# A change to a kernel

A Trainium2 kernel in raw Bass. Each change is traced through the code before it is run; then its result is given, and at the end why.

## The inputs

From the reference program:

~~~python
D_MODEL = 1024
BATCH = 1
SEQ = 256
DEPTH = 2
EPS = 1e-6
D_FF = 2816
MLA_HEADS = 8
MLA_Q_LORA = 256
MLA_KV_LORA = 128
MLA_NOPE = 64
MLA_ROPE = 32
MLA_V = 64
MLA_QK = MLA_NOPE + MLA_ROPE
ROPE_BASE = 10000.0
ATTN_BLOCK = 128
GDN_HEADS = 8
GDN_DK = 64
GDN_DV = 64
GDN_CONV = 4
GDN_CHUNK = 64
GDN_QKV_W = GDN_HEADS * (2 * GDN_DK + GDN_DV)
SG_GROUPS = 8
SG_WIDTH = 2048
SG_CHUNK = 128
AB_WIDTHS = (MLA_Q_LORA, MLA_KV_LORA, MLA_ROPE, GDN_QKV_W, GDN_HEADS * GDN_DV, GDN_HEADS, GDN_HEADS)
IN_AB = sum(AB_WIDTHS)
MIX_AB = MLA_HEADS * MLA_V + GDN_HEADS * GDN_DV
kernel_name = "hybrid_mla_gdn_sgmlp_macaron"
_drawn_inputs = setup_inputs
def setup_inputs(seed: int = 0) -> dict:
    key = jax.random.key(seed)
    ks = jax.random.split(key, 24)
    ne = (DEPTH + 1) // 2
    no = DEPTH // 2
    f32 = jnp.float32
    def nrm(k, shape, fan_in):
        return jax.random.normal(k, shape, f32) * (fan_in ** -0.5)
    def gain(k, shape, sd=0.05):
        return 1.0 + sd * jax.random.normal(k, shape, f32)
    dt = jnp.exp(jax.random.uniform(ks[15], (ne, GDN_HEADS), f32, np.log(0.001), np.log(0.1)))
    return {
        "x": jax.random.normal(ks[0], (BATCH, SEQ, D_MODEL), f32),
        "positions": (jnp.arange(SEQ, dtype=jnp.int32)[None, :]
                      + jax.random.randint(ks[1], (BATCH, 1), 0, 1024, jnp.int32)),
        "norm_w": gain(ks[2], (DEPTH, 3, D_MODEL)),
        "ffn_w_gate": nrm(ks[3], (DEPTH, 2, D_MODEL, D_FF), D_MODEL),
        "ffn_w_up": nrm(ks[4], (DEPTH, 2, D_MODEL, D_FF), D_MODEL),
        "ffn_w_down": nrm(ks[5], (DEPTH, 2, D_FF, D_MODEL), D_FF),
        "ab_w_in": nrm(ks[6], (ne, D_MODEL, IN_AB), D_MODEL),
        "mla_q_norm": gain(ks[7], (ne, MLA_Q_LORA)),
        "mla_w_q_b": nrm(ks[8], (ne, MLA_Q_LORA, MLA_HEADS * MLA_QK), MLA_Q_LORA),
        "mla_kv_norm": gain(ks[9], (ne, MLA_KV_LORA)),
        "mla_w_kv_b": nrm(ks[10], (ne, MLA_KV_LORA, MLA_HEADS * (MLA_NOPE + MLA_V)), MLA_KV_LORA),
        "mla_qk_norm_q": gain(ks[11], (ne, MLA_QK)),
        "mla_qk_norm_k": gain(ks[12], (ne, MLA_QK)),
        "gdn_conv_w": nrm(ks[13], (ne, GDN_CONV, GDN_QKV_W), GDN_CONV),
        "gdn_a_log": jnp.log(jax.random.uniform(ks[14], (ne, GDN_HEADS), f32, 1.0, 16.0)),
        "gdn_dt_bias": jnp.log(jnp.expm1(dt)),
        "gdn_out_norm": gain(ks[16], (ne, GDN_DV)),
        "ab_w_out": nrm(ks[17], (ne, MIX_AB, D_MODEL), MIX_AB),
        "sg_w_in": nrm(ks[18], (no, D_MODEL, 2 * SG_WIDTH), D_MODEL),
        "sg_v_norm": gain(ks[19], (no, SG_WIDTH)),
        "sg_w_s": nrm(ks[20], (no, SG_GROUPS, SG_CHUNK, SG_CHUNK), SG_CHUNK),
        "sg_b_s": gain(ks[21], (no, SG_GROUPS, SG_CHUNK), 0.1),
        "sg_w_out": nrm(ks[22], (no, SG_WIDTH, D_MODEL), SG_WIDTH),
    }
def setup_inputs(seed=0):
    import zlib
    import numpy as np
    out = dict(_drawn_inputs(seed))
    spreads = {}
    factors = {'mla_q_norm': 8.0,
     'mla_kv_norm': 4.805,
     'mla_qk_norm_q': 8.0,
     'mla_qk_norm_k': 8.0,
     'sg_v_norm': 9.916,
     'gdn_out_norm': 7.187,
     'sg_b_s': 3.335}
    for name, (base, spread) in spreads.items():
        noise = np.random.default_rng([zlib.crc32(name.encode()), seed]).standard_normal(out[name].shape)
        drawn = base * np.exp(spread * noise) if base else spread * noise
        out[name] = __import__('jax').numpy.asarray(drawn.astype(out[name].dtype))
    for name, factor in factors.items():
        out[name] = (out[name] * factor).astype(out[name].dtype)
    return out
~~~

## The kernel

This version passes the check below. Parts that the changes do not touch are left out, as marked.

~~~python
import numpy as np
import concourse.bass as bass
from concourse import mybir
from contextlib import ExitStack
P = 128
D_MODEL, SEQ, D_FF = 1024, 256, 2816
NT = SEQ // P
KD = D_MODEL // P
KF = D_FF // P
Q_LORA, KV_LORA, NOPE, ROPE, VDIM = 256, 128, 64, 32, 64
QK = NOPE + ROPE
HALF = ROPE // 2
# ... lines 13 to 15 left out
CONV = 4
# ... lines 17 to 21 left out
AW = AB_W + 2 * HEADS
SGW, GROUPS, CG = 2048, 8, 256
EPS = 1e-6
# ... lines 25 to 30 stand in the diff
    q = p % 64
# ... lines 32 to 38 stand in the diff
    ]
    for b in LEVELS:
        up = (q // (2 * b) == i64 // (2 * b)) & ((i64 // b) % 2 == 1) & ((q // b) % 2 == 0)
        parts.append((f"level{b}", up))
    parts.append(("future", np.where(i128 <= p, 0.0, -1.0e30)))
# ... lines 44 to 46 left out
    at, where = 0, {}
# ... lines 48 to 50 left out
    return np.ascontiguousarray(np.concatenate([a.astype(np.float32) for _, a in parts], axis=1)), where
def build_trunk(nc, x, positions, norm_w, w_gate, w_up, w_down, ab_in, q_norm, w_q_b, kv_norm, w_kv_b,
# ... lines 53 to 58 left out
    ds = bass.ds
    def rows(w, k0, kt, c0, cw):
        return w[k0 * P:(k0 + kt) * P, :].rearrange("(k p) n -> p k n", p=P)[:, :, c0:c0 + cw]
    units = []
    def unit(kt, width, *pieces):
        units.append((kt, width, pieces))
        return len(units) - 1
# ... lines 66 to 77 stand in the diff
    def ab_units():
        w = ab_in[0]
        base = len(units)
        for k0 in (0, 4):
            unit(4, AW, (0, rows(w, k0, 4, 0, AB_W)), (AB_W, rows(w, k0, 4, BA0, 2 * HEADS)))
# ... lines 83 to 88 left out
        for k0 in (0, 4):
# ... lines 90 to 94 left out
        base = len(units)
# ... lines 96 to 101 left out
    u_ffn = [0] * 4
    u_ffn[0] = ffn_units(0, 0)
    u_ab = ab_units()
    u_ffn[1] = ffn_units(0, 1)
    u_ffn[2] = ffn_units(1, 0)
    u_sg = sg_units()
    u_ffn[3] = ffn_units(1, 1)
    N_UNITS = len(units)
    arrivals, per_slot = [], [0] * SLOTS
    for j, (_, _, pieces) in enumerate(units):
# ... lines 112 to 115 left out
    with ctx:
        def sb(name, shape, dt=f32):
            return ctx.enter_context(nc.sbuf_tensor(name, shape, dt))
        sems = {}
        def S(name):
            if name not in sems:
                sems[name] = ctx.enter_context(nc.semaphore(name))
            return sems[name]
        X = sb("X", [P, NT, D_MODEL])
        C = sb("C", [P, n_const])
        param_rows = sb("param_rows", [N_ROWS, P])
        param_cols = sb("param_cols", [P, N_ROWS])
        pos_rows = sb("pos_rows", [NT, 2, P])
# ... lines 129 to 135 stand in the diff
            xTh = over.enter_context(nc.sbuf_tensor("xTh", [P, KD, SEQ], f32r))
            xTl = over.enter_context(nc.sbuf_tensor("xTl", [P, KD, SEQ], f32r))
        H1 = KF * SEQ
        XT0 = 2 * H1
        R0 = XT0 + 2 * KD * SEQ
        arena = sb("arena", [P, R0 + 8544])
        def at(off, *dims):
            n = int(np.prod(dims))
            v = arena[:, off:off + n]
            if len(dims) == 2:
                v = v.rearrange("p (a b) -> p a b", b=dims[1])
            if len(dims) == 3:
                v = v.rearrange("p (a b c) -> p a b c", b=dims[1], c=dims[2])
            return v
        cursor = [0]
        def tiny(*dims):
            n = int(np.prod(dims))
            v = small[:, cursor[0]:cursor[0] + n]
            cursor[0] += n
            if len(dims) == 2:
                v = v.rearrange("p (a b) -> p a b", b=dims[1])
            if len(dims) == 3:
                v = v.rearrange("p (a b c) -> p a b c", b=dims[1], c=dims[2])
            return v
        def const(name):
            o, n = const_at[name]
            return C[:, o:o + n]
        normT = param_cols[:, 0:48].rearrange("p (s k) -> p s k", k=KD)
# ... lines 164 to 172 stand in the diff
        v_norm_row = at(R0 + 2048, SGW)
        ws_raw = at(0, GROUPS, P)
        xs = at(0, NT, D_MODEL)
        qTm, kTm = at(0, HEADS, SEQ), at(2048, HEADS, SEQ)
        tmp, k_sq = at(4096, 1536), at(0, NT, HEADS * NOPE)
        scores = at(H1, 3, P)
# ... lines 179 to 188 left out
        (gU, Dec, DecB, Lm, Am, LT, AT) = [at(1024 * i, 1024) for i in range(7)]
        kbe, kt = at(9216, 1024), at(10240, 1024)
        LoffB, M1B = at(1024, 16, P), at(3072, 16, P)
        DB, DTB = at(7168, 16, P), at(R0 + 5472, 16, P)
        kT, qT, qdT, wT = [at(XT0 + 1024 * i, PAIRS, SEQ) for i in range(4)]
        qd = at(R0, NT, 512)
# ... lines 195 to 201 stand in the diff
        qk_ss = tiny(2, NT * HEADS)
        pe_ss = tiny(NT)
        k_pe, rope_tmp = tiny(NT, ROPE), tiny(4, NT, HALF)
        q_scale, q_nscale = tiny(NT, HEADS), tiny(NT, HEADS)
        qkn_q, qkn_k, gdn_w = tiny(QK), tiny(QK), tiny(DK)
# ... lines 207 to 210 left out
        eg = tiny(4, PAIRS)
        smax, nbias, row_sum, rden = tiny(3), tiny(2), tiny(NT, HEADS), tiny(NT, HEADS)
        v_ss = tiny(4)
        B = [ctx.enter_context(nc.psum_tensor(f"B{i}", [P, 512], f32)) for i in range(8)]
        def bc(ap, shape):
# ... lines 216 to 231 stand in the diff
            def load(dst, src, name):
# ... lines 233 to 270 stand in the diff
                sp_.dma_start(out[0, t * P:(t + 1) * P, :], X[:, t, :]).then_inc(S("out_stored"), 16)
            sp_.wait_ge(S("out_stored"), 32)
        @block.gpsimd
        def _(pool):
            def load(dst, src, name):
                pool.dma_start(dst, src).then_inc(S(name), 16)
# ... lines 277 to 298 left out
            mul(qm.rearrange("p t (h d) -> p (t h) d", d=QK), qm.rearrange("p t (h d) -> p (t h) d", d=QK),
                bc(qkn_q.unsqueeze(1), [P, NT * HEADS, QK])).then_inc(S("q_weighted"), 1)
# ... lines 301 to 305 left out
            for t in range(NT):
                mul(k4[:, t, :, 0:NOPE], kv4[:, t, :, 0:NOPE], bc(k_rs[:, t, :].unsqueeze(2), [P, HEADS, NOPE])
                    ).then_inc(S("k_ready"), 1)
                mul(k4[:, t, :, NOPE:QK], bc(k_pe[:, t:t + 1, :], [P, HEADS, ROPE]),
                    bc(k_rs[:, t, :].unsqueeze(2), [P, HEADS, ROPE])).then_inc(S("k_ready"), 1)
# ... lines 311 to 347 left out
            pool.wait_ge(S("x_updated"), 8)
            load(v_norm_row, bc(sg_norm, [P, SGW]), "sg_loaded")
            pool.wait_ge(S("x_updated"), 16)
# ... lines 351 to 354 left out
            for c in range(4):
                pool.wait_ge(S("v_scaled"), c + 1)
                nc.gpsimd.tensor_tensor(V[:, :, 512 * c:512 * c + 512], V[:, :, 512 * c:512 * c + 512],
                                        bc(v_norm_row[:, 512 * c:512 * c + 512].unsqueeze(1), [P, NT, 512]),
                                        ALU.mult).then_inc(S("v_ready"), 1)
# ... lines 360 to 420 stand in the diff
                            (48, conv_w[0].rearrange("j (b p) -> (j b) p", p=P)),
                            (96, q_norm[0].rearrange("(b p) -> b p", p=P)),
                            (98, kv_norm), (99, sg_bs[0])):
                act.dma_start(param_rows[r0:r0 + src.shape[0], :], src).then_inc(S("rows_loaded"), 16)
# ... lines 425 to 429 left out
            A(param_cols[:], B[7][:, 0:N_ROWS], ACT.Copy).then_inc(S("params_ready"), 1)
            act.wait_ge(S("angles"), 1)
            A(sinT, ang, ACT.Sin).then_inc(S("sines"), 1)
            A(cosT, ang, ACT.Sin, scale=0.5).then_inc(S("sines"), 1)
# ... lines 434 to 443 left out
            act.wait_ge(S("unit_done"), b + 2)
            for t in range(NT):
                A(PM[:, t, :], B[t][:, 0:AW], ACT.Copy).then_inc(S("pm_out"), 1)
# ... lines 447 to 454 left out
            def tap(i):
                act.wait_ge(S("unit_done"), C_UNIT[i] + 1)
                if i >= 2:
                    act.wait_ge(S("nt_sums"), i - 1)
                for s in range(2):
                    A(yc[:, i % 2, s, :], B[2 + i % 2][:, 256 * s:256 * s + 256], ACT.Copy,
                      scale=convT[:, 2 * i + s, CONV - 1:CONV]).then_inc(S("tap_done"), 1)
            def conv_silu(i):
                act.wait_ge(S("conv_done"), 2 * i + 2)
                A(yc[:, i % 2, :, :], yc[:, i % 2, :, :], ACT.Silu).then_inc(S("yc_ready"), 1)
            def nt_out(i):
                act.wait_ge(S("nt_sums"), i + 1)
                A(QKVn[i // 2][:, :, 256 * (i % 2):256 * (i % 2) + 256],
                  B[5][:].rearrange("p (t c) -> p t c", t=NT), ACT.Copy).then_inc(S("nt_out"), 1)
# ... lines 469 to 472 left out
            for k in range(3):
                act.wait_ge(S("cT_sums"), 2 if k == 2 else 1)
                A(hTh[:, k, :], (B[4][:, 256 * k:256 * k + 256] if k < 2 else B[5][:, 0:256]), ACT.Copy,
                  scale=(qn_col[:, k:k + 1] if k < 2 else kvn_col)).then_inc(S("cT_hi"), 1)
# ... lines 477 to 481 left out
            act.wait_ge(S("unit_done"), B_UNIT + 1)
            for t in range(NT):
                q0, q1 = (B[6], B[7]) if t == 0 else (B[0], B[1])
                A(qm[:, t, 0:512], q0[:], ACT.Copy).then_inc(S("q_out"), 1)
                A(qm[:, t, 512:768], q1[:, 0:256], ACT.Copy).then_inc(S("q_out"), 1)
            for t in range(NT):
                act.wait_ge(*((S("kv_sums"), 1) if t == 0 else (S("unit_done"), B_UNIT + 2)))
                q0, q1 = (B[4], B[5]) if t == 0 else (B[6], B[7])
                A(kvm[:, t, 0:512], q0[:], ACT.Copy).then_inc(S("kv_out"), 1)
                A(kvm[:, t, 512:1024], q1[:], ACT.Copy).then_inc(S("kv_out"), 1)
# ... lines 492 to 512 left out
            act.wait_ge(S("unit_done"), Z_UNIT + 2)
            for t in range(NT):
                A(SZ[:, t, :], B[t][:], ACT.Silu).then_inc(S("z_out"), 1)
# ... lines 516 to 519 left out
            A(beta, PM[:, :, AB_W:AB_W + HEADS], ACT.Exp, scale=-1.0).then_inc(S("gate_exps"), 1)
            A(gc, egc, ACT.Exp, scale=-1.0).then_inc(S("gate_exps"), 1)
# ... lines 522 to 524 left out
            def qkT_out(i):
                act.wait_ge(S("qkT_sums"), i + 1)
                dst, t, g = (qTm, kTm)[i // 4], i // 2 % 2, i % 2
# ... lines 528 to 532 left out
            for h in range(HEADS):
# ... lines 534 to 543 left out
                A(pT[:, h % 2, :], B[4][:, 0:3 * P], ACT.Copy).then_inc(S("pT_out"), 1)
            act.wait_ge(S("gc_ready"), 1)
            for c in range(2):
                for odd in range(2):
                    r = slice(64 * odd, 64 * odd + 64)
                    src = B[2 + c][r, 32:48].rearrange("p (t q o) -> p t q o", t=NT, o=2)[:, :, :, odd]
                    dst = eg[r].rearrange("p (t c) q -> p t c q", c=2)[:, :, c, :]
                    A(dst, src, ACT.Exp).then_inc(S("eg_ready"), 1)
# ... lines 552 to 554 left out
            A(Dec, Dec, ACT.Exp, scale=-1.0).then_inc(S("dec_exp"), 1)
            for i in range(6):
                act.wait_ge(S("dT_sums"), i + 1)
                A((qT, kT, qdT)[i // 2][:, 2 * (i % 2):2 * (i % 2) + 2, :],
                  B[i % 2][:].rearrange("p (q n) -> p q n", n=SEQ), ACT.Copy).then_inc(S("dT_out"), 1)
# ... lines 560 to 566 left out
            for n in range(5):
                for g in range(4):
# ... lines 569 to 571 left out
                    A(M1B[:, 4 * g:4 * g + 4, :], B[(12 * n + g) % 8][:].rearrange("p (h i) -> p h i", i=P),
                      ACT.Copy).then_inc(S("m1_ready"), 1)
# ... lines 574 to 577 left out
            for n in range(4):
# ... lines 579 to 581 left out
                A(v_new[r, :], B[0][r, :], ACT.Copy).then_inc(S("v_new_ready"), 1)
                act.wait_ge(S("o_sums"), n + 1)
                A(Y[r, t, 512:1024], B[1][r, :], ACT.Copy).then_inc(S("o_out"), 1)
# ... lines 585 to 601 left out
            for c in range(4):
                act.wait_ge(S("unit_done"), b + 2 * c + 2)
                if c == 0:
                    act.wait_ge(S("rstd_ready"), 5)
# ... lines 606 to 624 left out
            for c in range(4):
                act.wait_ge(S("unit_done"), b + 8 + 2 * c + 2)
# ... lines 627 to 630 left out
                for t in range(NT):
                    A(s_buf[:, t, :], B[2 * (c % 2) + t][:], ACT.Gelu, scale=rstd[:, t:t + 1]
                      ).then_inc(S("u_gelu"), 1)
                if c == 0:
                    gate_out(3)
# ... lines 636 to 643 stand in the diff
        @block.vector
        def _(dve):
            TT, TS, STT = nc.vector.tensor_tensor, nc.vector.tensor_scalar, nc.vector.scalar_tensor_tensor
            links = [0]
            def link(ins):
                links[0] += 1
                ins.then_inc(S("dve_chain"), 1)
                dve.wait_ge(S("dve_chain"), links[0])
            def rsqrt(dst, ss, n, inv):
                a, u, y = rs_a[:, 0:n], rs_t[:, 0:n], rs_y[:, 0:n]
                link(TS(u, ss, inv, EPS, ALU.mult, ALU.add))
                TS(a, ss, -0.5 * inv, -0.5 * EPS, ALU.mult, ALU.add).then_inc(S("minus_half"), 1)
# ... lines 656 to 659 left out
                for step in range(3):
                    link(TT(u, y, y, ALU.mult))
                    link(TT(u, u, a, ALU.mult))
                    ins = STT(dst if step == 2 else y, u, 1.5, y, ALU.add, ALU.mult)
                    if step < 2:
# ... lines 665 to 735 stand in the diff
            nc.vector.tensor_copy(pos_rows[:, 1, :], pos_rows[:, 0, :].bitcast(i32)).then_inc(S("pos_float"), 1)
            dve.wait_ge(S("pos_sums"), 1)
            link(nc.vector.tensor_copy(pos_f, B[6][:, 0:NT]))
            fr = const("freq")
            link(TT(ang, bc(pos_f.unsqueeze(2), [P, NT, HALF]), bc(fr.unsqueeze(1), [P, NT, HALF]), ALU.mult))
# ... lines 741 to 749 left out
            TS(ang, ang, edge, -edge, ALU.min, ALU.max).then_inc(S("angles"), 1)
            dve.wait_ge(S("sines"), 2)
            link(TT(cosT, cosT, cosT, ALU.mult))
            TS(cosT, cosT, -2.0, 1.0, ALU.mult, ALU.add).then_inc(S("sines_ready"), 1)
# ... lines 754 to 760 left out
            dve.wait_ge(S("rstd_ready"), 2)
            for t in range(NT):
                TS(xs[:, t, :], X[:, t, :], rstd[:, t:t + 1], None, ALU.mult).then_inc(S("xs_ready"), 1)
# ... lines 764 to 775 left out
            def conv(i):
                for s in range(2):
                    dve.wait_ge(S("tap_done"), 2 * i + 2)
                    src = B[2 + i % 2][:, 256 * s:256 * s + 256]
# ... lines 780 to 788 left out
            for k in range(3):
                dve.wait_ge(S("cT_hi"), (2, 2, 3)[k])
                STT(hTl[:, k, :], (B[4][:, 256 * k:256 * k + 256] if k < 2 else B[5][:, 0:256]),
                    (qn_col[:, k:k + 1] if k < 2 else kvn_col), hTh[:, k, :].bitcast(f32),
                    ALU.mult, ALU.subtract).then_inc(S("cT_lo"), 1)
# ... lines 794 to 824 left out
            TT(r2, v[2], v[3], ALU.add).then_inc(S("q_ready"), 1)
# ... lines 826 to 830 left out
            STT(egc, sp, -1.0, sp, ALU.mult, ALU.max).then_inc(S("a_abs"), 1)
# ... lines 832 to 849 left out
            for h in range(HEADS):
                src = B[6 + h % 2][:, 0:384].rearrange("p (b n) -> p b n", n=P)
# ... lines 852 to 856 left out
                nc.vector.tensor_copy(scores[:, 2, :], src[:, 2, :]).then_inc(S("score_out"), 1)
# ... lines 858 to 860 left out
                TT(nbias, smax[:, 0:2], q_nscale[:, :, h], ALU.mult).then_inc(S("softmax_in"), 1)
# ... lines 862 to 868 left out
            for t in range(NT):
                TT(Y[:, t, 0:512].rearrange("p (h d) -> p h d", d=VDIM),
                   B[t][:].rearrange("p (h d) -> p h d", d=VDIM),
                   bc(rden[:, t, :].unsqueeze(2), [P, HEADS, VDIM]), ALU.mult).then_inc(S("y_mla"), 1)
            gf = gdec.rearrange("p t h -> p (t h)")
            TT(gU.rearrange("p (m j) -> p m j", j=64), bc(gf.unsqueeze(2), [P, M, 64]),
               bc(cumul.unsqueeze(1), [P, M, 64]), ALU.mult).then_inc(S("gu_ready"), 1)
# ... lines 876 to 882 left out
            nc.vector.tensor_copy(rs_a[:, 0:16], gcf).then_inc(S("gc_ready"), 1)
# ... lines 884 to 890 left out
            TS(Dec, Dec, 0.0, None, ALU.max).then_inc(S("dec_diff"), 1)
# ... lines 892 to 910 left out
            for src, mask, dst, clear in ((Lm, "first", DB, "d_clear"), (LT, "level1", DTB, "dt_clear")):
# ... lines 912 to 916 left out
                for r in HC:
                    TT(dst[r, :, r], eye[r, :, :], m3(gU)[r, :, :], ALU.subtract).then_inc(S("d_ready"), 1)
# ... lines 919 to 932 left out
            for n in range(3):
                for odd in range(2):
                    r, e = slice(64 * odd, 64 * odd + 64), slice(64 * odd, 64 * odd + 64)
                    decay = bc(eg[r, n, :].unsqueeze(2), [64, PAIRS, 64])
                    TT(s_dec[r, :, e], state[r, :, e], decay, ALU.mult).then_inc(S("state_decayed"), 1)
# ... lines 938 to 951 left out
            hs = head_ss.rearrange("p (t h) -> p t h", t=NT).unsqueeze(3)
            link(TT(O4, O4, bc(hs, [P, NT, HEADS, DK]), ALU.mult))
            dve.wait_ge(S("z_weighted"), 1)
            TT(Y[:, :, 512:1024], Y[:, :, 512:1024], SZ, ALU.mult).then_inc(S("y_gdn"), 1)
# ... lines 956 to 962 stand in the diff
            ffn(2)
            b = u_sg
            x_lo(XT[4], 4)
            lo(b + 3)
            row_norm(4)
            for c in range(4):
# ... lines 969 to 972 left out
                r4 = v_ss.rearrange("p (t g) -> p t g", g=2).unsqueeze(3)
                TT(v4, v4, bc(r4, [P, NT, 2, CG]), ALU.mult).then_inc(S("v_scaled"), 1)
                lo(b + 2 * c + 5)
# ... lines 976 to 990 stand in the diff
            mm, transpose = nc.tensor.matmul, nc.tensor.transpose
            def split_mm(out_ap, lh, ll, rh, rl, first, last):
                mm(out_ap, lh, rh, start=first, stop=False)
                mm(out_ap, lh, rl, start=False, stop=False)
                return mm(out_ap, ll, rh, start=False, stop=last)
# ... lines 996 to 1027 stand in the diff
                            mm(outs[n], sh[:, kk, tok], wl[:, k, cols[n]], start=False, stop=False)
                        for n in range(2):
                            last = mm(outs[n], sl[:, kk, tok], wh[:, k, cols[n]], start=False, stop=z)
                        if final and z and t == 0:
                            last.then_inc(S("tok0_done"), 1)
                    last.then_inc(S("unit_done"), 1)
            def x_transposes(xi, src, waits):
# ... lines 1035 to 1054 stand in the diff
                    def waits(t):
                        if t == 0:
                            pe.wait_ge(S("x_loaded"), 16)
                else:
# ... lines 1059 to 1089 stand in the diff
            pe.wait_ge(S("pos_float"), 1)
            transpose(B[6][:, 0:NT], pos_rows[:, 1, :], ident[0:NT, 0:NT]).then_inc(S("pos_sums"), 1)
            ffn(0)
# ... lines 1093 to 1095 left out
            x_transposes(XT[1], xs, lambda t: pe.wait_ge(S("xs_ready"), t + 1))
            for u in range(2):
                pe.wait_ge(S("xT_lo"), 8 * XT[1] + 4 * u + 4)
                gemm(b + u, (0, 1), 4 * u, KD, XS)
            def channels(i):
                j = C_UNIT[i]
                wh, wl = slot(j)
# ... lines 1103 to 1105 left out
                for s in range(2):
                    cols = slice(P * s, P * s + P)
# ... lines 1108 to 1110 left out
                last.then_inc(S("unit_done"), 1)
# ... lines 1112 to 1125 left out
            for k in range(3):
                for t in range(NT):
                    dst = B[4][:, 256 * k + P * t:256 * k + P * t + P] if k < 2 else B[5][:, P * t:P * t + P]
# ... lines 1129 to 1135 left out
            wh, wl = slot(B_UNIT)
# ... lines 1137 to 1144 left out
            last.then_inc(S("unit_done"), 1)
            begin(B_UNIT + 1)
            wh, wl = slot(B_UNIT + 1)
            for t in range(NT):
                pe.wait_ge(*((S("q_out"), 2) if t else (S("nt_out"), 1)))
                for n in range(2):
                    tok, c0 = slice(P * t, P * t + P), 512 * n
# ... lines 1152 to 1155 left out
            last.then_inc(S("unit_done"), 1)
# ... lines 1157 to 1167 left out
            for i in range(8):
                src, t, g = (qm, km)[i // 4], i // 2 % 2, i % 2
# ... lines 1170 to 1299 left out
            for n in range(4):
# ... lines 1301 to 1324 left out
                if n < 3:
                    for q in range(PAIRS):
                        last = mm(B[2][:, P * q:P * q + P], kt[r, 512 * t + P * q:512 * t + P * q + P],
                                  v_new[r, P * q:P * q + P], start=True, stop=True)
# ... lines 1329 to 1335 stand in the diff
            ffn(2)
            b = u_sg
            x_transposes(XT[4], X, lambda t: pe.wait_ge(S("x_updated"), 12 + 2 * (t + 1)))
# ... lines 1339 to 1349 left out
            for c in range(8):
                for u in range(2):
                    if c == 0:
                        pe.wait_ge(S("xT_lo"), 8 * XT[4] + 4 * u + 4)
# ... lines 1354 to 1358 left out
                if c == 0:
                    pe.wait_ge(S("ws_masked"), 1)
                    for g in range(GROUPS):
                        last = transpose(B[6 + g // 4][:, P * (g % 4):P * (g % 4) + P], ws_raw[:, g, :], ident)
                        if g % 4 == 3:
                            last.then_inc(S("wsT_sums"), 1)
                elif c <= 4:
# ... lines 1366 to 1381 stand in the diff
        "gdn_a_log", "gdn_dt_bias", "gdn_out_norm", "ab_w_out", "sg_w_in", "sg_v_norm", "sg_w_s",
        "sg_b_s", "sg_w_out"]
def kernel(**inputs):
# ... lines 1385 to 1396 left out
~~~

## The check

Each version is built for the chip and then run in the instruction-level simulator with its race detector on. The run must end, and the outputs must be finite and agree with the reference within bounds. A version can fail by a data race, a semaphore race, a deadlock, NaN or inf, wrong values, a read of memory that it has not written, or a refusal by the build. The simulator fills memory that was never written with NaN and refuses most reads of bytes that still belong to an earlier tile.

## Change 1, to the kernel above

~~~diff
--- before.py
+++ after.py
@@ -25,6 +25,7 @@
 SLOT = 2048
 SLOTS = 4
 LEVELS = (1, 2, 4, 8, 16, 32)
+PAIRS_F = D_FF // 256
 def constants():
     p = np.arange(P)[:, None]
     i64, i128 = np.arange(64)[None, :], np.arange(P)[None, :]
@@ -32,7 +33,7 @@
     parts = [
         ("ident", i128 == p),
         ("cumul", q <= i64),
-        ("ones", np.ones((P, 64))),
+        ("ones", np.ones((P, P))),
         ("causal", i64 <= q),
         ("eye64", i64 == q),
         ("first", (q // 2 == i64 // 2) & (q % 2 == 1) & (i64 % 2 == 0)),
@@ -66,12 +67,9 @@
     def ffn_units(l, s):
         g, u, d = w_gate[l, s], w_up[l, s], w_down[l, s]
         base = len(units)
-        for c in range(5):
+        for c in range(PAIRS_F):
             for w in (g, u):
-                for k0 in (0, 4):
-                    unit(4, 512, (0, rows(w, k0, 4, 512 * c, 512)))
-        for w in (g, u):
-            unit(8, 256, (0, rows(w, 0, 8, 2560, 256)))
+                unit(8, 256, (0, rows(w, 0, 8, 256 * c, 256)))
         for k in range(KF // 2):
             unit(2, 1024, (0, rows(d, 2 * k, 2, 0, 1024)))
         return base
@@ -129,7 +127,7 @@
         raw = sb("raw", [P, SLOTS, SLOT])
         whi = sb("whi", [P, SLOTS, SLOT], f32r)
         wlo = sb("wlo", [P, SLOTS, SLOT], f32r)
-        small = sb("small", [P, 1010])
+        small = sb("small", [P, 1012])
         with ExitStack() as over:
             hTh = over.enter_context(nc.sbuf_tensor("hTh", [P, KF, SEQ], f32r))
             hTl = over.enter_context(nc.sbuf_tensor("hTl", [P, KF, SEQ], f32r))
@@ -164,9 +162,14 @@
         convT = param_cols[:, 48:96].rearrange("p (j b) -> p b j", j=CONV)
         qn_col, kvn_col = param_cols[:, 96:98], param_cols[:, 98:99]
         bsT = param_cols[:, 99:107]
-        ident, cumul, ones64 = const("ident"), const("cumul"), const("ones")
+        ident, cumul, ones128 = const("ident"), const("cumul"), const("ones")
+        ones64 = ones128[:, 0:64]
         s_buf = at(R0, NT, 512)
         h_buf = at(R0 + 1024, NT, 512)
+        gate = at(R0 + 4096, 2, 512)
+        prod = at(R0 + 5120, 2, 512)
+        r_row = at(R0 + 6144, SEQ)
+        r_diag = at(R0 + 6400, NT, P)
         squares = [at(R0, 1024), at(R0 + 1024, 1024)]
         wsT = at(4096, GROUPS, P)
         V = at(R0 + 4096, NT, SGW)
@@ -195,7 +198,7 @@
         state = at(R0 + 1024, PAIRS, P)
         v_new = at(3072, 512)
         s_dec = at(3584, PAIRS, P)
-        sumsq, rstd = tiny(2), tiny(2)
+        sumsq, rstd, half_rstd = tiny(2), tiny(2), tiny(2)
         rs_a, rs_t, rs_y = tiny(32), tiny(32), tiny(32)
         c_ss, c_rs = tiny(4), tiny(4)
         head_ss = tiny(16)
@@ -216,16 +219,16 @@
             return ap.broadcast_to(shape)
         def unit_view(ring, j, kt, width):
             return ring[:, j % SLOTS, 0:kt * width].rearrange("p (k n) -> p k n", n=width)
-        X_BANK = [4, 5, 2, 3]
+        X_BANK = {0: [4, 5, 2, 3], 1: [4, 5, 2, 3], 2: [4, 5, 2, 3], 3: [4, 5, 2, 3], 4: [0, 1, 2, 3],
+                  5: [0, 1, 2, 3], 6: [4, 5, 2, 3]}
         N_LIVE = {"ffn0": 33, "ab": u_ffn[1]}.get(stop_after, N_UNITS)
         FFN_SUB = [0, 2, 3, 5]
-        HT_FREE = 2
         D_BANK = ((6, 7), (0, 1))
+        F_BANK = ((6, 7), (4, 5))
         N_SMALL = 5
         B_UNIT, Z_UNIT = u_ab + 5, u_ab + 10
         C_UNIT = [u_ab + i for i in (2, 3, 4, 7, 8, 9)]
         XT = [0, 1, 3, 4, 5, 6]
-        HT = {0: 0, 2: 11, 3: 22, 4: 33, 5: 41}
         block = ctx.enter_context(nc.Block())
         @block.sync
         def _(sp_):
@@ -233,38 +236,28 @@
                 sp_.dma_start(dst, src).then_inc(S(name), 16)
             load(X[:], x[0].rearrange("(t p) d -> p t d", p=P), "x_loaded")
             load(C[:], const_dram, "const_loaded")
-            def load_unit(j, shift=None):
+            def load_unit(j):
                 kt, width, pieces = units[j]
-                turn = 0 if shift is None else shift[0]
                 if j >= SLOTS:
-                    sp_.wait_ge(S("lo_ready"), turn * SLOTS + (j - SLOTS + 1))
-                for c0, src in (pieces if shift is None else [(0, shift[1])]):
+                    sp_.wait_ge(S("lo_ready"), j - SLOTS + 1)
+                for c0, src in pieces:
                     dst = unit_view(raw, j, kt, width)[:, :, c0:c0 + src.shape[2]]
                     sp_.dma_start(dst, src).then_inc(S(f"raw_loaded{j % SLOTS}"), 16)
-            def ffn_loads(base, l, s):
-                for j in range(base, base + 4):
+            def ffn_loads(base):
+                for j in range(base, base + 33):
                     load_unit(j)
-                with sp_.Fori(0, 4) as turn:
-                    i = 4
-                    for w in (w_gate, w_up):
-                        for k0 in (0, 4):
-                            src = w[l, s, k0 * P:(k0 + 4) * P, :].rearrange("(k p) n -> p k n", p=P)
-                            load_unit(base + i, (turn, src[:, :, ds(turn * 512 + 512, 512)]))
-                            i += 1
-                for j in range(base + 20, base + 33):
-                    load_unit(j)
-            ffn_loads(u_ffn[0], 0, 0)
+            ffn_loads(u_ffn[0])
             if stop_after == "ffn0":
                 pass
             else:
                 for j in range(u_ab, u_ab + 16):
                     load_unit(j)
             if stop_after not in ("ffn0", "ab"):
-                ffn_loads(u_ffn[1], 0, 1)
-                ffn_loads(u_ffn[2], 1, 0)
+                ffn_loads(u_ffn[1])
+                ffn_loads(u_ffn[2])
                 for j in range(u_sg, u_sg + 24):
                     load_unit(j)
-                ffn_loads(u_ffn[3], 1, 1)
+                ffn_loads(u_ffn[3])
             n_x = {"ffn0": 1, "ab": 2}.get(stop_after, 6)
             for t in range(NT):
                 sp_.wait_ge(S("x_updated"), 4 * (n_x - 1) + 2 * (t + 1))
@@ -360,61 +353,51 @@
         @block.scalar
         def _(act):
             A = nc.scalar.activation
-            def hi(j, turn=0):
+            def hi(j):
                 if j >= N_LIVE:
                     return
                 kt, width, _ = units[j]
-                act.wait_ge(S(f"raw_loaded{j % SLOTS}"), turn * 16 + 16 * arrivals[j])
+                act.wait_ge(S(f"raw_loaded{j % SLOTS}"), 16 * arrivals[j])
                 if j >= SLOTS:
-                    act.wait_ge(S("unit_done"), turn * SLOTS + (j - SLOTS + 1))
+                    act.wait_ge(S("unit_done"), j - SLOTS + 1)
                 A(whi[:, j % SLOTS, 0:kt * width], raw[:, j % SLOTS, 0:kt * width], ACT.Copy
                   ).then_inc(S("hi_ready"), 1)
             def x_hi(xi, norm=None):
                 for k in range(KD):
                     act.wait_ge(S("xT_sums"), 4 * xi + k // 2 + 1)
-                    A(xTh[:, k, :], B[X_BANK[k // 2]][:, 256 * (k % 2):256 * (k % 2) + 256], ACT.Copy,
+                    A(xTh[:, k, :], B[X_BANK[xi][k // 2]][:, 256 * (k % 2):256 * (k % 2) + 256], ACT.Copy,
                       scale=1.0 if norm is None else normT[:, norm, k:k + 1]).then_inc(S("xT_hi"), 1)
             def x_squares(s):
                 for t in range(NT):
                     if s > 0:
                         act.wait_ge(S("x_updated"), 4 * (s - 1) + 2 * (t + 1))
                     A(squares[t], X[:, t, :], ACT.Square, accum_out=sumsq[:, t:t + 1]).then_inc(S("x_squared"), 1)
-            def hT_hi(done, k0, n_blocks, turn=None):
-                for b in range(0, n_blocks, 2):
-                    act.wait_ge(S("hT_sums"), (0 if turn is None else turn * 2) + (done + b // 2 + 1))
-                    dst = hTh[:, k0 + b:k0 + b + 2, :] if turn is None else hTh[:, ds(turn * 4 + b, 2), :]
-                    A(dst, B[4 + b // 2][:].rearrange("p (b n) -> p b n", n=SEQ), ACT.Copy
-                      ).then_inc(S("hT_hi"), 1)
-            def silu_gate(f, c, width, turn=0):
-                act.wait_ge(S("unit_done"), turn * SLOTS + u_ffn[f] + (4 * c + 2 if c < 5 else 21))
-                if c == 0:
-                    act.wait_ge(S("rstd_ready"), FFN_SUB[f] + 1)
-                else:
-                    act.wait_ge(S("h_ready"), turn * 2 + (12 * f + 2 * c))
-                for t in range(NT):
-                    A(s_buf[:, t, 0:width], B[t][:, 0:width], ACT.Silu, scale=rstd[:, t:t + 1]
-                      ).then_inc(S("silu_done"), 1)
+            def sg_hT_hi(c):
+                for bank in range(2):
+                    act.wait_ge(S("sgT_sums"), 2 * c + bank + 1)
+                    A(hTh[:, 4 * c + 2 * bank:4 * c + 2 * bank + 2, :],
+                      B[4 + bank][:].rearrange("p (b n) -> p b n", n=SEQ), ACT.Copy).then_inc(S("sgT_hi"), 1)
+            def silu_gate(f, c):
+                n = PAIRS_F * f + c
+                act.wait_ge(S("gate_scaled"), n + 1)
+                A(gate[:, c % 2, :], gate[:, c % 2, :], ACT.Silu).then_inc(S("silu_done"), 1)
+            def prod_hi(f, c):
+                n = PAIRS_F * f + c
+                act.wait_ge(S("prod_ready"), n + 1)
+                A(hTh[:, 2 * c:2 * c + 2, :], prod[:, c % 2, :].rearrange("p (b n) -> p b n", n=SEQ), ACT.Copy
+                  ).then_inc(S("prod_hi"), 1)
             def ffn(f):
                 s, base = FFN_SUB[f], u_ffn[f]
                 x_hi(XT[s], s)
                 hi(base + 3)
                 x_squares(s)
-                hi(base + 4)
-                silu_gate(f, 0, 512)
-                for j in (5, 6, 7):
-                    hi(base + j)
-                with act.Fori(0, 4) as turn:
-                    hi(base + 8, turn)
-                    silu_gate(f, 1, 512, turn)
-                    hi(base + 9, turn)
-                    hT_hi(HT[s], 0, 4, turn)
-                    hi(base + 10, turn)
-                    hi(base + 11, turn)
-                silu_gate(f, 5, 256)
-                hi(base + 24)
-                hT_hi(HT[s] + 8, 16, 4)
-                hi(base + 25)
-                hT_hi(HT[s] + 10, 20, 2)
+                act.wait_ge(S("r_sums"), f + 1)
+                A(r_row, B[6][:, 0:SEQ], ACT.Copy).then_inc(S("r_row_ready"), 1)
+                for c in range(PAIRS_F):
+                    hi(base + 2 * c + 4)
+                    silu_gate(f, c)
+                    hi(base + 2 * c + 5)
+                    prod_hi(f, c)
                 for j in range(26, 36):
                     hi(base + j)
             for r0, src in ((0, norm_w.rearrange("l s (k p) -> (l s k) p", p=P)),
@@ -636,8 +619,8 @@
                 hi(b + 8 + 2 * c + 4)
                 hi(b + 8 + 2 * c + 5)
                 if c >= 1:
-                    hT_hi(HT[4] + 2 * (c - 1), 4 * (c - 1), 4)
-            hT_hi(HT[4] + 6, 12, 4)
+                    sg_hT_hi(c - 1)
+            sg_hT_hi(3)
             for j in range(20, 27):
                 hi(b + j)
             ffn(3)
@@ -665,71 +648,74 @@
                         link(ins)
                 return ins
             halves = [0]
-            def lo(j, turn=0):
+            def lo(j):
                 if j >= N_LIVE:
                     return
                 kt, width, _ = units[j]
-                dve.wait_ge(S("hi_ready"), turn * SLOTS + (j + 1))
+                dve.wait_ge(S("hi_ready"), j + 1)
                 n = kt * width
                 TT(wlo[:, j % SLOTS, 0:n], raw[:, j % SLOTS, 0:n], whi[:, j % SLOTS, 0:n].bitcast(f32),
                    ALU.subtract).then_inc(S("lo_ready"), 1)
             def x_lo(xi, norm=None):
                 for k in range(KD):
                     dve.wait_ge(S("xT_hi"), 8 * xi + 2 * (k // 2) + 2)
-                    STT(xTl[:, k, :], B[X_BANK[k // 2]][:, 256 * (k % 2):256 * (k % 2) + 256],
+                    STT(xTl[:, k, :], B[X_BANK[xi][k // 2]][:, 256 * (k % 2):256 * (k % 2) + 256],
                         1.0 if norm is None else normT[:, norm, k:k + 1], xTh[:, k, :].bitcast(f32),
                         ALU.mult, ALU.subtract).then_inc(S("xT_lo"), 1)
             def row_norm(s):
                 dve.wait_ge(S("x_squared"), 2 * s + 2)
                 rsqrt(rstd, sumsq, 2, 1.0 / D_MODEL).then_inc(S("rstd_ready"), 1)
-            def hT_lo(done, k0, n_blocks, turn=None):
-                for b in range(0, n_blocks, 2):
-                    dve.wait_ge(S("hT_hi"), (0 if turn is None else turn * 2) + (done + b // 2 + 1))
-                    if turn is None:
-                        dst, top = hTl[:, k0 + b:k0 + b + 2, :], hTh[:, k0 + b:k0 + b + 2, :]
-                    else:
-                        dst, top = hTl[:, ds(turn * 4 + b, 2), :], hTh[:, ds(turn * 4 + b, 2), :]
-                    TT(dst, B[4 + b // 2][:].rearrange("p (b n) -> p b n", n=SEQ), top.bitcast(f32),
-                       ALU.subtract).then_inc(S("hT_lo"), 1)
-            def up_product(f, c, width, turn=0):
-                dve.wait_ge(S("unit_done"), turn * SLOTS + u_ffn[f] + (4 * c + 4 if c < 5 else 22))
-                for t in range(NT):
-                    dve.wait_ge(S("silu_done"), turn * 2 + (12 * f + 2 * c + t + 1))
-                    STT(h_buf[:, t, 0:width], B[2 + t][:, 0:width], rstd[:, t:t + 1], s_buf[:, t, 0:width],
-                        ALU.mult, ALU.mult).then_inc(S("h_ready"), 1)
-            def x_update(s, end_unit, factor):
+            def sg_hT_lo(c):
+                for bank in range(2):
+                    dve.wait_ge(S("sgT_hi"), 2 * c + bank + 1)
+                    m = slice(4 * c + 2 * bank, 4 * c + 2 * bank + 2)
+                    TT(hTl[:, m, :], B[4 + bank][:].rearrange("p (b n) -> p b n", n=SEQ), hTh[:, m, :].bitcast(f32),
+                       ALU.subtract).then_inc(S("sgT_lo"), 1)
+            def scale_gate(f, c):
+                dve.wait_ge(S("unit_done"), u_ffn[f] + 2 * c + 1)
+                if c == 0:
+                    dve.wait_ge(S("r_row_ready"), f + 1)
+                TT(gate[:, c % 2, :].rearrange("p (b n) -> p b n", n=SEQ),
+                   B[2 * (c % 2)][:].rearrange("p (b n) -> p b n", n=SEQ),
+                   bc(r_row.unsqueeze(1), [P, 2, SEQ]), ALU.mult).then_inc(S("gate_scaled"), 1)
+            def product(f, c):
+                n = PAIRS_F * f + c
+                dve.wait_ge(S("unit_done"), u_ffn[f] + 2 * c + 2)
+                dve.wait_ge(S("silu_done"), n + 1)
+                TT(prod[:, c % 2, :], B[2 * (c % 2) + 1][:], gate[:, c % 2, :], ALU.mult
+                   ).then_inc(S("prod_ready"), 1)
+            def prod_lo(f, c):
+                n = PAIRS_F * f + c
+                dve.wait_ge(S("prod_hi"), n + 1)
+                TT(hTl[:, 2 * c:2 * c + 2, :], prod[:, c % 2, :].rearrange("p (b n) -> p b n", n=SEQ),
+                   hTh[:, 2 * c:2 * c + 2, :].bitcast(f32), ALU.subtract).then_inc(S("prod_lo"), 1)
+            def x_update(s, end_unit, factor, banks):
                 dve.wait_ge(S("tok0_done"), s + 1)
                 for t in range(NT):
                     if t:
                         dve.wait_ge(S("unit_done"), end_unit)
                     for n in range(2):
                         xv = X[:, t, 512 * n:512 * n + 512]
-                        STT(xv, B[D_BANK[t][n]][:], factor, xv, ALU.mult, ALU.add).then_inc(S("x_updated"), 1)
+                        STT(xv, B[banks[t][n]][:], factor[t], xv, ALU.mult, ALU.add).then_inc(S("x_updated"), 1)
             def ffn(f):
                 s, base = FFN_SUB[f], u_ffn[f]
                 x_lo(XT[s], s)
                 lo(base + 3)
                 row_norm(s)
-                for j in (4, 5, 6):
-                    lo(base + j)
-                up_product(f, 0, 512)
-                lo(base + 7)
-                with dve.Fori(0, 4) as turn:
-                    lo(base + 8, turn)
-                    lo(base + 9, turn)
-                    hT_lo(HT[s], 0, 4, turn)
-                    lo(base + 10, turn)
-                    up_product(f, 1, 512, turn)
-                    lo(base + 11, turn)
-                lo(base + 24)
-                hT_lo(HT[s] + 8, 16, 4)
-                up_product(f, 5, 256)
-                lo(base + 25)
-                hT_lo(HT[s] + 10, 20, 2)
+                dve.wait_ge(S("rstd_ready"), s + 1)
+                for t in range(NT):
+                    TS(r_diag[:, t, :], ident, rstd[:, t:t + 1], None, ALU.mult).then_inc(S("r_diag_ready"), 1)
+                link(TS(half_rstd, rstd, 0.5, None, ALU.mult))
+                for c in range(PAIRS_F):
+                    scale_gate(f, c)
+                    lo(base + 2 * c + 4)
+                    product(f, c)
+                    lo(base + 2 * c + 5)
+                    prod_lo(f, c)
                 for j in range(26, 36):
                     lo(base + j)
-                x_update(s, base + 33, 0.5)
-            nc.vector.memset(rs_a, 0.0).then_inc(S("hT_lo"), HT_FREE)
+                x_update(s, base + 33, [half_rstd[:, t:t + 1] for t in range(NT)], F_BANK)
+            link(nc.vector.memset(rs_a, 0.0))
             for j in range(3):
                 lo(j)
             dve.wait_ge(S("pos_loaded"), 16)
@@ -956,7 +942,7 @@
             x_lo(2)
             for j in range(16, 19):
                 lo(b + j)
-            x_update(1, b + 16, 1.0)
+            x_update(1, b + 16, [1.0, 1.0], D_BANK)
             if stop_after == "ab":
                 return
             ffn(1)
@@ -976,15 +962,15 @@
             for c in range(4):
                 lo(b + 8 + 2 * c + 4)
                 if c >= 1:
-                    hT_lo(HT[4] + 2 * (c - 1), 4 * (c - 1), 4)
+                    sg_hT_lo(c - 1)
                 dve.wait_ge(S("u_gelu"), 2 * c + 2)
                 dve.wait_ge(S("gate_ready"), 4 * c + 4)
                 TT(h_buf, s_buf, V[:, :, 512 * c:512 * c + 512], ALU.mult).then_inc(S("y_ready"), 1)
                 lo(b + 8 + 2 * c + 5)
-            hT_lo(HT[4] + 6, 12, 4)
+            sg_hT_lo(3)
             for j in range(20, 27):
                 lo(b + j)
-            x_update(4, b + 24, 1.0)
+            x_update(4, b + 24, [1.0, 1.0], D_BANK)
             ffn(3)
         @block.tensor
         def _(pe):
@@ -996,32 +982,34 @@
             def slot(j):
                 kt, width, _ = units[j]
                 return unit_view(whi, j, kt, width), unit_view(wlo, j, kt, width)
-            def begin(j, turn=0):
-                pe.wait_ge(S("lo_ready"), turn * SLOTS + (j + 1))
-            def gemm(j, banks, k0, k_all, srcs, turn=0):
+            def begin(j):
+                pe.wait_ge(S("lo_ready"), j + 1)
+            def gemm(j, banks, k0, k_all, srcs):
                 kt, width, _ = units[j]
                 wh, wl = slot(j)
                 sh, sl = srcs
-                begin(j, turn)
+                begin(j)
                 for k in range(kt):
                     for t in range(NT):
                         tok = slice(P * t, P * t + P)
                         last = split_mm(B[banks[t]][:, 0:width], sh[:, k0 + k, tok], sl[:, k0 + k, tok],
                                         wh[:, k, :], wl[:, k, :], k0 + k == 0, k0 + k == k_all - 1)
                 last.then_inc(S("unit_done"), 1)
-            def down(base, n_units, srcs, done_before=0, upto=None):
+            def down(base, n_units, srcs, banks, done_before=0, upto=None, hidden=None):
                 sh, sl = srcs
                 for i in range(done_before, n_units if upto is None else upto):
                     j = base + i
                     wh, wl = slot(j)
                     begin(j)
+                    if hidden is not None:
+                        pe.wait_ge(S("prod_lo"), hidden + i + 1)
                     final = i == n_units - 1
                     order = [(k, t) for t in range(NT) for k in range(2)] if final else \
                             [(k, t) for k in range(2) for t in range(NT)]
                     for k, t in order:
                         kk, tok = 2 * i + k, slice(P * t, P * t + P)
                         a, z = kk == 0, kk == 2 * n_units - 1
-                        outs = [B[D_BANK[t][n]][:] for n in range(2)]
+                        outs = [B[banks[t][n]][:] for n in range(2)]
                         cols = [slice(0, 512), slice(512, 1024)]
                         for n in range(2):
                             mm(outs[n], sh[:, kk, tok], wh[:, k, cols[n]], start=a, stop=False)
@@ -1035,20 +1023,32 @@
                 for t in range(NT):
                     waits(t)
                     for k in range(KD):
-                        last = transpose(B[X_BANK[k // 2]][:, 256 * (k % 2) + P * t:256 * (k % 2) + P * t + P],
+                        last = transpose(B[X_BANK[xi][k // 2]][:, 256 * (k % 2) + P * t:256 * (k % 2) + P * t + P],
                                          src[:, t, P * k:P * k + P], ident)
                         if t == NT - 1 and k % 2:
                             last.then_inc(S("xT_sums"), 1)
-            def h_transposes(n_blocks, banks_read, turn=0):
-                for bank in range(n_blocks // 2):
-                    pe.wait_ge(S("hT_lo"), turn * 2 + (HT_FREE + banks_read + bank + 1))
+            def sg_h_transposes(c):
+                for bank in range(2):
+                    if c:
+                        pe.wait_ge(S("sgT_lo"), 2 * (c - 1) + bank + 1)
                     for i in range(2):
                         for t in range(NT):
                             f = P * (2 * bank + i)
                             last = transpose(B[4 + bank][:, 256 * i + P * t:256 * i + P * t + P],
                                              h_buf[:, t, f:f + P], ident)
-                    last.then_inc(S("hT_sums"), 1)
+                    last.then_inc(S("sgT_sums"), 1)
             XS, HS = (xTh, xTl), (hTh, hTl)
+            def blocks(j, bank, xi=None):
+                wh, wl = slot(j)
+                begin(j)
+                for s in range(2):
+                    cols = slice(P * s, P * s + P)
+                    for k in range(KD):
+                        if xi is not None and s == 0:
+                            pe.wait_ge(S("xT_lo"), 8 * xi + max(k + 1, 2))
+                        last = split_mm(B[bank][:, 256 * s:256 * s + 256], wh[:, k, cols], wl[:, k, cols],
+                                        xTh[:, k, :], xTl[:, k, :], k == 0, k == KD - 1)
+                last.then_inc(S("unit_done"), 1)
             def ffn(f):
                 s, base = FFN_SUB[f], u_ffn[f]
                 if s == 0:
@@ -1059,31 +1059,20 @@
                     def waits(t):
                         pe.wait_ge(S("x_updated"), 4 * (s - 1) + 2 * (t + 1))
                 x_transposes(XT[s], X, waits)
-                for i, banks in ((0, (0, 1)), (2, (2, 3))):
-                    for u in range(2):
-                        pe.wait_ge(S("xT_lo"), 8 * XT[s] + (4 * u + 4 if i == 0 else 8))
-                        gemm(base + i + u, banks, 4 * u, KD, XS)
-                with pe.Fori(0, 4) as turn:
-                    pe.wait_ge(S("silu_done"), turn * 2 + (12 * f + 2))
-                    gemm(base + 4, (0, 1), 0, KD, XS, turn)
-                    gemm(base + 5, (0, 1), 4, KD, XS, turn)
-                    pe.wait_ge(S("h_ready"), turn * 2 + (12 * f + 2))
-                    h_transposes(4, HT[s] - 2, turn)
-                    gemm(base + 6, (2, 3), 0, KD, XS, turn)
-                    gemm(base + 7, (2, 3), 4, KD, XS, turn)
-                pe.wait_ge(S("silu_done"), 12 * f + 10)
-                gemm(base + 20, (0, 1), 0, KD, XS)
-                pe.wait_ge(S("h_ready"), 12 * f + 10)
-                h_transposes(4, HT[s] + 6)
-                gemm(base + 21, (2, 3), 0, KD, XS)
-                pe.wait_ge(S("silu_done"), 12 * f + 12)
-                pe.wait_ge(S("hT_lo"), HT_FREE + HT[s] + 10)
-                down(base + 22, 11, HS, upto=2)
-                pe.wait_ge(S("h_ready"), 12 * f + 12)
-                h_transposes(2, HT[s] + 8)
-                down(base + 22, 11, HS, done_before=2, upto=10)
-                pe.wait_ge(S("hT_lo"), HT_FREE + HT[s] + 11)
-                down(base + 22, 11, HS, done_before=10)
+                for c in range(PAIRS_F):
+                    n = PAIRS_F * f + c
+                    if c >= 2:
+                        pe.wait_ge(S("gate_scaled"), n - 1)
+                    blocks(base + 2 * c, 2 * (c % 2), XT[s] if c == 0 else None)
+                    if c == 0:
+                        pe.wait_ge(S("r_diag_ready"), 2 * f + 2)
+                        for t in range(NT):
+                            last = mm(B[6][:, P * t:P * t + P], ones128, r_diag[:, t, :], start=True, stop=True)
+                        last.then_inc(S("r_sums"), 1)
+                    if c >= 2:
+                        pe.wait_ge(S("prod_ready"), n - 1)
+                    blocks(base + 2 * c + 1, 2 * (c % 2) + 1)
+                down(base + 22, 11, HS, F_BANK, hidden=PAIRS_F * f)
             pe.wait_ge(S("const_loaded"), 16)
             pe.wait_ge(S("rows_loaded"), 80)
             transpose(B[7][:, 0:N_ROWS], param_rows[:], ident[0:N_ROWS, 0:N_ROWS]).then_inc(S("param_sums"), 1)
@@ -1329,7 +1318,7 @@
                     last.then_inc(S("s_sums"), 1)
             x_transposes(2, Y, lambda t: pe.wait_ge(S("y_gdn"), 1))
             pe.wait_ge(S("xT_lo"), 24)
-            down(b + 12, 4, XS)
+            down(b + 12, 4, XS, D_BANK)
             if stop_after == "ab":
                 return
             ffn(1)
@@ -1366,16 +1355,16 @@
                     gates(c - 1)
                 else:
                     pe.wait_ge(S("y_ready"), c - 4)
-                    h_transposes(4, HT[4] + 2 * (c - 5) - 2)
+                    sg_h_transposes(c - 5)
             pe.wait_ge(S("gate_ready"), 16)
             pe.wait_ge(S("u_gelu"), 8)
-            pe.wait_ge(S("hT_lo"), HT_FREE + HT[4] + 6)
-            down(b + 16, 8, HS, upto=2)
+            pe.wait_ge(S("sgT_lo"), 6)
+            down(b + 16, 8, HS, D_BANK, upto=2)
             pe.wait_ge(S("y_ready"), 4)
-            h_transposes(4, HT[4] + 4)
-            down(b + 16, 8, HS, done_before=2, upto=6)
-            pe.wait_ge(S("hT_lo"), HT_FREE + HT[4] + 8)
-            down(b + 16, 8, HS, done_before=6)
+            sg_h_transposes(3)
+            down(b + 16, 8, HS, D_BANK, done_before=2, upto=6)
+            pe.wait_ge(S("sgT_lo"), 8)
+            down(b + 16, 8, HS, D_BANK, done_before=6)
             ffn(3)
 _INS = ["x", "positions", "norm_w", "ffn_w_gate", "ffn_w_up", "ffn_w_down", "ab_w_in", "mla_q_norm",
         "mla_w_q_b", "mla_kv_norm", "mla_w_kv_b", "mla_qk_norm_q", "mla_qk_norm_k", "gdn_conv_w",
~~~

### Trace

1. Hunks in order.
 - `PAIRS_F` = 2816//256 = 11. The "ones" constant grows from 64 to 128 columns.
 - `ffn_units`: 22 gate/up units of 8x256, then 11 down units.
 - `small` goes from 1010 to 1012. New arena views `gate`, `prod`, `r_row`, `r_diag`; new tiny `half_rstd`.
 - `X_BANK` is keyed by xi. `F_BANK` is added; `HT` and `HT_FREE` go.
 - Sync: the loads are unrolled without `Fori`.
 - Scalar: `silu_gate`, `prod_hi`, `r_row`, `sg_hT_hi`.
 - Vector: `scale_gate`, `product`, `prod_lo`, `r_diag`, per-token `factor`, `sg_hT_lo`.
 - Tensor: `blocks`, the ones matmul into B[6], `down` with `banks` and `hidden`, `sg_h_transposes`.

2. Units. The old count is 5*4+2+11 = 33, the new one 22+11 = 33, so `u_ab` and later bases hold. Each 8*256 unit fills 2048 of `SLOT`. `load_unit(j)` waits `lo_ready` at j-3, so a slot's next DMA follows the full use of its last one. Closed.

3. Space, in bytes per partition. X 8192, param_rows 512, param_cols 107*4 = 428, pos_rows 1024, three rings 98304, small 4048. The arena has R0 = 11264+4096 = 15360, so 23904*4 = 95616. C shows 128+64+128+64+64+64+384+128 = 1024 columns; 16 for "freq" gives 4160. The sum is 212284. The Trainium skill gives 224 KiB less 16 KiB, about 208 KiB, so on what is printed about 500 are left. Growth is 256+8. The exact column count of C is partly in left-out lines, so the margin is thin but positive on what is printed.

4. Arena views. `gate` is R0+4096..5120, `prod` ..6144, `r_row` ..6400, `r_diag` ..6656, all inside 8544. `squares` ends at R0+2048. Does `v_norm_row`, loaded at `x_updated` 8 and live through ffn(1) and ffn(2), overlap? It covers R0+2048..4096 and ends where `gate` begins. V starts at R0+4096, but it belongs to the sg phase, after ffn(2) and before ffn(3). `r_diag` is first written in ffn(3) after `x_squared`, which follows `x_updated` 20, and that follows all gates. DTB at R0+5472 is a mixer buffer, consumed before the mixer's `x_updated`. Whether a left-out Pool line writes this range during ffn(0) cannot be seen.

5. Arithmetic. `blocks` takes weight columns as stationary and xT as moving: output partition = feature, free = token, 256 columns for each s. The ones matmul gives sum over p of `r_diag[p, n]` = rstd of token n on all 128 partitions. `scale_gate` multiplies by it before Silu, as needed. `product` leaves the up half without rstd; `half_rstd[:, t:t+1]` supplies 0.5*rstd per token row in `x_update`. rstd is constant over features, so it commutes with the down product. `prod` block s of pair c goes to `hTh[:, 2c+s]`; down unit i reads kk = 2i, 2i+1, and its rows are those blocks. Values agree.

6. Accumulation bits. Both s groups of `blocks` share a bank and each starts with `start=True`. The Trainium skill (PSUM) says this clears the bank's bits, not its data. Group s=0 has finished by then, so its sum stays. The two B[6] matmuls are single-shot. Closed.

7. Banks at ffn entry. For xi=4 the transposes write banks 0..3 while `x_update` of ffn(1) still reads B[4], B[5] for token 1. They are disjoint, which the old map would not give. Does `blocks(base, 0, 4)` then overwrite bank 0 while k=0,1 are being split? At k=0 it waits `xT_lo` 8*xi+2, so both readers of bank 0 are done. At k=7 it waits 8*xi+8, which frees banks 1..3 for the later blocks. For xi=5 (sg), u=0 waits 4 conversions, freeing banks 0 and 1; u=1 waits 8. For xi=6 the previous update uses `D_BANK` 6,7,0,1, clear of 4,5,2,3. For xi=1, `xs_ready` follows `rstd_ready` 2, hence all four updates. For xi=3 the source is `D_BANK` again. No collision.

8. B[6] and the down banks. In ffn(0), B[6] held the position transpose; DVE reads it under `link` before `r_diag_ready`, and PE waits `2 * f + 2`. Later f have waited on all earlier updates through `x_transposes`. Scalar reads B[6] into `r_row`; does down overwrite it too early? PE at c=2 waits `gate_scaled` 11f+1, which follows `r_row_ready`. B[4], B[5] were released by `xT_lo`, and for xi=4 by the `x_updated` waits of `x_transposes`. Closed.

9. Steady banks. At c=2 (f=0), PE waits `gate_scaled` 1 before bank 0 and `prod_ready` 1 before bank 1. At c=10 the waits are 9 and 9, counts belonging to c=8, same banks. For f=3, c=10: n=43, waits 42, and c=8 raises count 33+9 = 42. c=0,1 of a later ffn lean on `x_updated`. DVE reads 0 or 2 only after `unit_done`, while PE writes the other banks.

10. Progress, first trip.
 - ACT: hi(base+3), x_squares, then `r_sums`.
 - PE: blocks(base), whose `lo_ready` base+1 is old, then `r_diag_ready`.
 - DVE: x_lo, lo(base+3), row_norm, r_diag, then scale_gate(0) waiting `unit_done` base+1 and `r_row_ready`.

 No cycle. ACT hi(base+4) needs `unit_done` base+1; lo(base+4) follows scale_gate; hi(base+5) needs base+2, which PE reaches without c=1. product needs silu, then prod_hi, then prod_lo. Middle trip c=5: hi(base+14) needs `unit_done` base+11, which is gate c=5; PE needs lo(base+10) from c=3 and `gate_scaled` of c=3. Last trip c=10: hi(base+24) needs base+21, and hi(base+25) needs base+22; both are block units. Down unit 0 needs lo(base+22), from c=9, and `prod_lo` 11f+1; unit 10 needs 11f+11. Units 26..35 run after the loop, 33..35 being the next phase's first three. No deadlock.

11. Double buffers. `gate[c%2]` is rewritten at c; product(c-2) read it, and DVE waited `prod_hi` for c-2, which follows that read's completion. `prod[c%2]` has readers prod_hi(c-2), waited on, and prod_lo(c-2) on DVE itself. Is that last one ordered? It is: product(c) waits `silu_done`, which needs scale_gate(c) complete, a DVE instruction issued after prod_lo(c-2). The RAW from `half_rstd` is under `link`, and `r_diag` reads rstd after `rstd_ready`. `hTl` reads `hTh` after `prod_hi`.

12. Removed `hT_lo` with HT_FREE. In sg the c=0 transposes formerly waited for a count met in ffn(2), so no ordering disappears there. New counts: c=3 waits `sgT_lo` 5 and 6; down upto 2 waits 6 and upto 6 reads kk to 11, six pairs; the rest wait for 8. The memset of `rs_a` is now linked, and `links` counts it.

13. Operand rules. `scale_gate` and `product` take one PSUM input and one SBUF input each on DVE. The ones matmul uses fp32 on both sides with N=128. The `factor` pointer is [P,1]. Output store waits 22 and 24, both met. `tok0_done` rises once per phase, s+1.

14. Weighing. No fault is found in the printed code. The riskiest access is `blocks` writing bank 0 at xi=4 while the xT split drains it, closed by `pe.wait_ge(S("xT_lo"), 8 * xi + max(k + 1, 2))`. What remains is the thin SBUF margin and left-out users of R0+4096..6656 during ffn(0). The forecast is a pass.

Verdict before the run: it passes the check (chance of passing: 86 in 100).

### Result

The version passed the check. It also gave the right result on a Trainium2 chip.

## Why change 1 passed

A near version failed with a data race:

~~~text
RaceCondition: Single-core race (core 0)
WRITE(arena) without proper synchronization with prior op WRITE(arena) that updates sg_loaded to 16, but this WRITE only waited on sg_loaded >= 0. The prior op is SDMA packets on SWDGE queue 0 (qPoolDynamic) engines 0,1,2,3,4,5,6,7,8,9,10,11,12,13,14,15 (#5 on engine 0).
Prior Instruction I-503 :  PL DMACopy wait:S[x_updated]>=8 out=[dt.float32@arena_set+17408:[[23904, 128], [1, 2048]]] in=[dt.float32@in_sg_v_norm_set:[[0, 128], [1, 2048]]] queue=qPoolDynamic mode=Copy oob_is_err=True cce_op=AluOpType.bypass single_packet=False ant_dge_precooked=False  update:S[sg_loaded]+=16
[cut]
~~~

From that version to this one:

~~~diff
--- before.py
+++ after.py
@@ -167,8 +167,8 @@
         s_buf = at(R0, NT, 512)
         h_buf = at(R0 + 1024, NT, 512)
-        gate = at(R0 + 2048, 2, 512)
-        prod = at(R0 + 3072, 2, 512)
-        r_row = at(R0 + 4096, SEQ)
-        r_diag = at(R0 + 4352, NT, P)
+        gate = at(R0 + 4096, 2, 512)
+        prod = at(R0 + 5120, 2, 512)
+        r_row = at(R0 + 6144, SEQ)
+        r_diag = at(R0 + 6400, NT, P)
         squares = [at(R0, 1024), at(R0 + 1024, 1024)]
         wsT = at(4096, GROUPS, P)
~~~

The easiest place to break is the arena placement of the new FFN scratch. `v_norm_row = at(R0 + 2048, SGW)` covers R0+2048 to R0+4096. Pool fills it after only `pool.wait_ge(S("x_updated"), 8)`, so the DMA may be in flight during ffn(1), and the row must survive ffn(2) until Pool's `V` multiply reads it.

With R0 = 15360 the row starts at 17408, the `arena_set+17408` of I-503. The near version put `gate` at R0+2048 and `prod` at R0+3072, exactly over the row. Its message reports a write that "only waited on sg_loaded >= 0". The second writer is not named; likely it is `scale_gate` writing `gate` in ffn(1). Had the load landed first, the FFN would have overwritten the row (not run).

`gate = at(R0 + 4096, 2, 512)` starts where the row ends, and `prod`, `r_row` and `r_diag` follow up to R0+6656. That range lies inside `V`, but in the printed code `V` is live only between ffn(2) and ffn(3). FFN writes of ffn(3) come after `x_updated` 20.

The deciding rule comes from the message: a later write over bytes that a DMA writes must be ordered after that DMA's completion. The FFN never waits on `sg_loaded`, so disjoint bytes are what protect it.

The trace in hindsight. The forecast was right. Step 4 decided it: it asked whether `v_norm_row`, "loaded at `x_updated` 8", overlaps the scratch, and found that it ends where `gate` begins, the very edge the near version crossed. Step 14 ranked the bank 0 write at xi=4 as riskier; the near run points to the arena instead.

Step 3 rested on left-out constants for its spare bytes; the build settles that the kernel fits. Step 4 left open a hidden Pool write to R0+4096..6656 during ffn(0); the race detector reported none. The sub-range order of `prod_lo` and the next `product` in step 11 also drew no report.

To carry over. When a change places new scratch in a hand-laid arena, list every view over those bytes that a DMA fills early for a later phase, and compare the DMA's actual start wait, not its phase of use, with every scratch write up to the last read of that view.
